# A change to a kernel

A Trainium2 kernel in raw Bass. Each change is traced through the code before it is run; then its result is given, and at the end why.

## The inputs

From the reference program:

~~~python
D_MODEL = 1024
BATCH = 1
SEQ = 1024
DEPTH = 2
N_A = max(1, DEPTH // 2)
N_B = DEPTH - N_A
D_CONV = D_MODEL
CONV_K = 3
N_HEADS = 16
HEAD_DIM = D_MODEL // N_HEADS
D_ATTN = N_HEADS * HEAD_DIM
Q_BLOCK = 128
EPS = 1e-6
DEPTH_2 = 1
N_MIXERS = 2
N_MEM = 256
MIX_WIDTH = D_MODEL
MEM_HEADS = 4
MEM_WIDTH = MIX_WIDTH // 4
MEM_HEAD_DIM = MEM_WIDTH // MEM_HEADS
MAIN_WIDTH = MIX_WIDTH - MEM_WIDTH
MLA_HEADS = 12
QK_NOPE = 64
QK_ROPE = 32
V_HEAD = MAIN_WIDTH // MLA_HEADS
Q_LORA = (3 * D_MODEL) // 8
KV_LORA = D_MODEL // 4
ROPE_THETA = 10000.0
FNET_GROUPS = 4
FNET_GROUP_DIM = MAIN_WIDTH // FNET_GROUPS
MLA_IN = Q_LORA + KV_LORA + QK_ROPE + MEM_WIDTH + MIX_WIDTH
FNET_IN = MAIN_WIDTH + MEM_WIDTH + MIX_WIDTH
_drawn_inputs = setup_inputs
def setup_inputs(seed=0):
    out = dict(first_inputs(seed))
    for name, value in second_inputs(seed + 1).items():
        if name != "x":
            out[name + "_2"] = value
    return out
def setup_inputs(seed=0):
    import zlib
    import numpy as np
    out = dict(_drawn_inputs(seed))
    spreads = {}
    factors = {'a_mod_b': 3.899,
     'a_norm_g': 3.713,
     'kv_mod_b': 8.0,
     'kv_norm_g': 8.0,
     'b_mod_b': 8.0,
     'b_norm_g': 8.0,
     'final_norm_g': 2.879,
     'norm_g_l0_2': 8.0,
     'q_norm_g_l0_2': 8.0,
     'kv_norm_g_l0_2': 8.0,
     'mem_norm_g_l0_2': 8.0,
     'final_norm_g_2': 2.791}
    for name, (base, spread) in spreads.items():
        noise = np.random.default_rng([zlib.crc32(name.encode()), seed]).standard_normal(out[name].shape)
        drawn = base * np.exp(spread * noise) if base else spread * noise
        out[name] = __import__('jax').numpy.asarray(drawn.astype(out[name].dtype))
    for name, factor in factors.items():
        out[name] = (out[name] * factor).astype(out[name].dtype)
    return out
~~~

## The kernel

This version passes the check below. Parts that the changes do not touch are left out, as marked.

~~~python
import math
from contextlib import ExitStack
import numpy as np
import concourse.bass as bass
import concourse.mybir as mybir
F32 = mybir.dt.float32
F32R = mybir.dt.float32r
I32 = mybir.dt.int32
ALU = mybir.AluOpType
ACT = mybir.ActivationFunctionType
AX = mybir.AxisListType
P = 128
D = 1024
KT = D // P
TOK = 1024
HALF = 512
EPS = 1e-6
HEAD = 64
SB_HEADS = 16
MLA_HEADS = 12
ROPE = 32
RH = ROPE // 2
MEM_HEADS = 4
N_MEM = 256
Q_LORA_T = 3
KV_LORA_T = 2
GATE0 = 8
L0_COLS = [0, 128, 256, 384, 512, 640, 672, 800] + [928 + P * j for j in range(8)]
STAGES = [("a_in", 32), ("a_out", 8), ("kv", 16), ("qz", 16), ("b_out", 8), ("l0", 16),
          ("uq", 9), ("ukv", 12), ("mem", 4), ("l0_out", 8)]
FIRST = {}
_n = 0
for _name, _count in STAGES:
    FIRST[_name] = _n
    _n += _count
CHUNKS = _n
COUNT = dict(STAGES)
KTILES = {"uq": Q_LORA_T, "ukv": KV_LORA_T}
VECTORS = [("c", 8), ("a_b", 24), ("kv_b", 16), ("b_b", 24), ("a_g", 8), ("kv_g", 8), ("b_g", 8),
           ("f1_g", 8), ("l0_g", 8), ("q_g", 3), ("ckv_g", 2), ("mem_g", 8), ("f2_g", 8),
           ("conv", 24), ("freq", 1)]
COL = {}
_n = 0
for _name, _count in VECTORS:
    COL[_name] = _n
    _n += _count
NVEC = _n
TWO_PI = 2.0 * math.pi
C1 = 6.28125
C2 = float(np.float32(np.round((TWO_PI - C1) * 2.0 ** 23) / 2.0 ** 23))
C3 = TWO_PI - C1 - C2
MAGIC = 1.5 * 2.0 ** 23
PI_F = float(np.nextafter(np.float32(math.pi), np.float32(0)))
SLOT_W = TOK + 4
LOOP = True
def repeat(eng, first, end, body):
    if LOOP and end - first > 1:
        with eng.Fori(first, end) as i:
            body(i)
    else:
        for i in range(first, end):
            body(i)
def build(nc, wall, vecs, xT, mod_a, mod_rest, pos, memT, out):
    ctx = ExitStack()
    def sb(name, shape, dt=F32):
        return ctx.enter_context(nc.sbuf_tensor(name, shape, dt))
    def sem(name):
        return ctx.enter_context(nc.semaphore(name))
    def dram(name, shape):
        return nc.dram_tensor(name, shape, F32, kind="Internal").ap()
    y_d = dram("y_d", [KT, P, TOK])
    kv_d = dram("kv_d", [2 * D, TOK])
    qz_d = dram("qz_d", [2 * D, TOK])
    o_d = dram("o_d", [D, TOK])
    l0_d = dram("l0_d", [16 * P, TOK])
    q2_d = dram("q2_d", [9 * P, TOK])
    qr_d = dram("qr_d", [2, MLA_HEADS * RH, TOK])
    kr_d = dram("kr_d", [ROPE, TOK])
    kv2_d = dram("kv2_d", [MLA_HEADS * P, TOK])
    mkv_d = dram("mkv_d", [4 * P, N_MEM])
    br_d = dram("br_d", [D, TOK])
    cs_d = dram("cs_d", [2, 6 * RH, TOK])
    with ctx:
        R = sb("R", [P, KT * TOK])
        HH = sb("HH", [P, KT * TOK], F32R)
        HL = sb("HL", [P, KT * TOK], F32R)
        WST = sb("WST", [P, 2, D])
        WH = sb("WH", [P, 2, D], F32R)
        WL = sb("WL", [P, 2, D], F32R)
        ACC = sb("ACC", [P, 6, TOK])
        XS = sb("XS", [P, 3, TOK])
        SC = sb("SC", [P, 4, SLOT_W])
        QH = sb("QH", [P, 2, TOK], F32R)
        QL = sb("QL", [P, 2, TOK], F32R)
        VV = sb("VV", [P, TOK], F32R)
        VS = sb("VS", [P, 2, TOK], F32R)
        IDF = sb("IDF", [P, P])
        IDR = sb("IDR", [P, P], F32R)
        ONE = sb("ONE", [P, P])
        LATER = sb("LATER", [P, P])
        VEC = sb("VEC", [P, NVEC])
        CS = sb("CS", [P, KT])
        MOD = sb("MOD", [P, 64])
        GS = sb("GS", [P, 24])
        SM = sb("SM", [P, 4, 8])
        COLS = sb("COLS", [P, 8, 4])
        PS = ctx.enter_context(nc.psum_tensor("PS", [P, 8, HALF], F32))
# ... lines 108 to 145 left out
        tr_done = sem("tr_done")
        th_done = sem("th_done")
# ... lines 148 to 160 left out
        def rk(k):
            return R[:, bass.ds(k * TOK, TOK)]
        def hk(h, k, n=TOK):
            return h[:, k * TOK:k * TOK + n]
        def two(ap):
            return ap.rearrange("p (a b) -> p a b", a=2)
        def chunk_psum(par, ntok=TOK):
            return PS[:, 2 * par:2 * par + 2, :] if ntok == TOK else PS[:, 2 * par, 0:ntok]
        def like(ap, ntok=TOK):
            return two(ap) if ntok == TOK else ap
        def vcol(name, k=0, n=1):
            return VEC[:, COL[name] + k:COL[name] + k + n]
        def work(s, n=TOK):
            return SC[:, s, 0:n]
        def xs(s, n=TOK, rows=P):
            return XS[0:rows, s, 0:n]
        def tiles(t):
            return t.rearrange("(m p) n -> m p n", p=P)
        def mem_tile(k):
            return ACC[:, 4 + k // 4, (k % 4) * N_MEM:(k % 4 + 1) * N_MEM]
        def wall_at(g):
            return wall[bass.ds(g, 1)].rearrange("a p n -> (a p) n")
        XSN = {}
        at = [0, 0, 0]
        def plan(stage, slots, dmas=None):
            for n, s in enumerate(slots):
                at[s] += 16 * (dmas[n] if dmas else 1)
                XSN[stage, n] = (s, at[s])
# ... lines 189 to 200 left out
        def xs_count(stage, n0, per, i):
            s, c = XSN[stage, n0]
            if (stage, n0 + per) not in XSN:
                return s, c
            return s, c + (XSN[stage, n0 + per][1] - c) * i
# ... lines 206 to 211 left out
        for name, kts in [("a_in", 8), ("kv", 8), ("qz", 8), ("b_out", 8), ("x3", 8), ("l0", 8),
                          ("uq", 3), ("ukv", 2), ("mem", 8), ("l0_out", 8)]:
            T0[name] = tb
            tb += kts
        SQ, STAT, sq = {}, {}, 0
        for n, (name, c) in enumerate([("a_in", 8), ("kv", 8), ("x3", 8), ("l0", 8), ("uq", 3),
                                       ("ukv", 2), ("mem", 8), ("final", 8)]):
            SQ[name], STAT[name] = (sq, c, sq + n), n
            sq += c
        ES0, es = {}, [0, 0]
        for name in ("kv", "qz", "l0", "uq", "ukv", "mem"):
            ES0[name] = tuple(es)
            for m in range(COUNT[name]):
                es[m % 2] += 16
        ES_END = tuple(es)
        G0 = {"b_out": 0, "l0_out": 64}
        TABLE_STEPS = 18
        ROPE_STEPS = 6
        class Pass:
            def __init__(self, name, heads, rows, causal, scale, nk):
                self.name, self.heads, self.rows, self.causal = name, heads, rows, causal
                self.scale, self.nk, self.stacked = scale, nk, rows == HEAD
                self.nkt = [(t + 1 if causal else nk // P) for t in range(8)]
                self.halves = [(n + 3) // 4 for n in self.nkt]
                self.vsteps = (nk // P + 3) // 4
                self.before = [sum(self.halves[:t]) for t in range(8)]
                self.per = sum(self.halves)
        sbk = Pass("sb", SB_HEADS, HEAD, True, 1.0 / math.sqrt(HEAD), TOK)
        mla = Pass("mla", MLA_HEADS, HEAD + ROPE, False, 1.0 / math.sqrt(HEAD + ROPE), TOK)
        mmx = Pass("memory", MEM_HEADS, HEAD, False, 1.0 / math.sqrt(HEAD), N_MEM)
        heads = th = tl = soft = 0
        for a in (sbk, mla, mmx):
            a.head0, a.th0, a.tl0, a.soft0 = heads, th, tl, soft
            heads += a.heads
            th += a.heads * a.per
            tl += a.heads * (a.per + a.vsteps)
            soft += 0 if a.causal else 8 * a.heads
        def th_count(a, h, t, half):
            return a.th0 + h * a.per + a.before[t] + half + 1
        def tl_count(a, h, t, half, last=False):
            n = a.tl0 + h * (a.per + a.vsteps) + a.vsteps + a.before[t] + half + 1
            return n + (a.vsteps if t == 7 and not last else 0)
        def v_count(a, h, step, first=False):
            if first:
                return a.tl0 + step + 1
            return a.tl0 + (h - 1) * (a.per + a.vsteps) + a.vsteps + a.before[7] + step + 1
        def heads_of(eng, a, body):
            body(0, 0, True, False)
            body(1, 1, False, False)
            def pair(i):
                for j in range(2):
                    body(2 * i + j, j, False, False)
            repeat(eng, 1, a.heads // 2 - 1, pair)
            body(a.heads - 2, 0, False, False)
            body(a.heads - 1, 1, False, True)
        def keys_by_queries(H, a, t, half):
            lo, hi = 4 * half, min(a.nkt[t], 4 * half + 4)
            hf, q = t // 4, (t % 4) * P
            v = H[:, 4096 * hf:4096 * hf + 4096].rearrange("p (k q) -> p k q", q=HALF)
            return v[:, lo:hi, q:q + P], hi - lo
        def v_parity(a, step, j, first=False):
            if first:
                return (a.tl0 + step) % 2
            odd = (a.per + a.vsteps) % 2
            return (a.tl0 + odd * (1 - j) + a.vsteps + a.before[7] + step) % 2
        def parity(a, t, half, j=0, last=False):
            odd = (a.per + a.vsteps) % 2
            extra = a.vsteps if t == 7 and not last else 0
            return (a.tl0 + odd * j + a.vsteps + a.before[t] + half + extra) % 2
        block = ctx.enter_context(nc.Block())
        @block.sync
        def _(sp):
            def xs_load(slot, dst, src):
                sp.dma_start(dst, src).then_inc(xs_loaded[slot], 16)
            def load_chunk(g, par):
                sp.wait_ge(w_lo, g - 1)
                sp.dma_start(WST[:, par, :], wall_at(g)).then_inc(w_loaded[par], 16)
            def stream(first, end):
                if (end - first) % 2:
                    load_chunk(first, first % 2)
                    first += 1
                def pair(i):
                    for j in range(2):
                        load_chunk(first + 2 * i + j, (first + j) % 2)
                repeat(sp, 0, (end - first) // 2, pair)
# ... lines 297 to 309 left out
            def a_in(c, first):
                def mod_tile(i):
                    slot, _ = XSN["mod_rest", i]
                    if first and i < 3:
                        sp.wait_ge(tab_stored, 32)
                    else:
                        sp.wait_ge(mod_acc, 16 + 6 * c + i - 2)
                    xs_load(slot, xs(slot),
                            mod_rest[bass.ds(6 * c + i, 1)].rearrange("a p n -> (a p) n"))
                for i in range(4):
                    load_chunk(4 * c + i + 2, i % 2)
                    if i == 1 and not first:
                        sp.wait_ge(y_ready, c)
                        sp.dma_start(y_d[bass.ds(c - 1, 1)].rearrange("a p n -> (a p) n"), work(2))\
# ... lines 324 to 339 left out
            def rows(t, r, n):
                return t[bass.ds(r, n), :]
            def load_head(a, h):
                g = 3 * (a.head0 + h)
                sp.wait_ge(qk_lo, g - 2 if not (isinstance(h, int) and h == 0) else g)
                if a is mla:
                    xs_load(0, XS[0:HEAD, 0, :], rows(q2_d, HEAD * h, HEAD))
# ... lines 347 to 349 left out
                else:
                    for s in range(2):
                        xs_load(0, XS[HEAD * s:HEAD * s + HEAD, 0, :],
                                rows(qz_d, HEAD * h, HEAD) if a is sbk else
                                rows(l0_d, 6 * P + HEAD * h, HEAD))
                sp.wait_ge(qk_lo, g - 1 if not (isinstance(h, int) and h == 0) else g)
                if a is mla:
                    xs_load(1, XS[0:HEAD, 1, :], rows(kv2_d, P * h, HEAD))
# ... lines 358 to 363 left out
                for s in range(2):
# ... lines 365 to 367 left out
                    xs_load(2, XS[HEAD * s:HEAD * s + HEAD, 2, 0:a.nk], src)
            def store_out(a, h, hf, row0, dst):
                sp.wait_ge(oo_done, 2 * (a.head0 + h) + hf + 1)
                sp.dma_start(dst[bass.ds(row0 + HEAD * h, HEAD), hf * HALF:(hf + 1) * HALF],
                             ACC[0:HEAD, 2 + hf, 0:HALF]).then_inc(o_stored[hf], 16)
            def attend(a, dst, row0):
                load_head(a, 0)
                def head(h, j, first, last):
                    if not last:
                        load_head(a, h + 1)
                    if not first:
                        store_out(a, h - 1, 1, row0, dst)
                    store_out(a, h, 0, row0, dst)
                heads_of(sp, a, head)
                store_out(a, a.heads - 1, 1, row0, dst)
            def load_product(stage, name, product, gate0, gate_d, stored):
                for s in range(2):
                    sp.wait_ge(o_stored[s], 16 * stored)
                for k in range(8):
                    if k >= 2:
                        sp.wait_ge(t_ready, T0[name] + k - 1)
                    sp.dma_start(work(k % 2), gate_d[gate0 + k]).then_inc(gate_loaded[k % 2], 16)
                    if k >= 3:
                        sp.wait_ge(h_ready, H0[name] + k - 2)
                    xs_load(k % 3, xs(k % 3), product[k * P:(k + 1) * P, :])
# ... lines 393 to 407 left out
            for b in range(3):
# ... lines 409 to 416 left out
                for s in range(2):
                    sp.wait_ge(rope_seq, ROPE_STEPS * b + 3 * s + 3)
                    dst = kr_d[RH * s:RH * s + RH, :] if b == 2 else \
                        qr_d[s][6 * RH * b:6 * RH * b + n, :]
                    sp.dma_start(dst, SC[0:n, 2 + s, 0:TOK]).then_inc(rope_stored[s], 16)
            for k in range(KV_LORA_T):
                if k == 0:
# ... lines 424 to 449 left out
            def lo_chunk(g, par):
                pool.wait_ge(w_hi, g + 1)
                gp.tensor_tensor(WL[:, par, :], WST[:, par, :], WH[:, par, :].bitcast(F32),
                                 ALU.subtract).then_inc(w_lo, 1)
            def lo_chunks(first, end):
                if (end - first) % 2:
                    lo_chunk(first, first % 2)
                    first += 1
                def pair(i):
                    for j in range(2):
                        lo_chunk(first + 2 * i + j, (first + j) % 2)
                repeat(pool, 0, (end - first) // 2, pair)
# ... lines 462 to 485 left out
            def lo_heads(a):
                lo_head(a, 0, 0)
                heads_of(pool, a, lambda h, j, first, last:
                         None if last else lo_head(a, h + 1, 1 - j))
# ... lines 490 to 498 left out
        def _(act):
            sc = nc.scalar
            def stage(name, bodies, round_next=True):
                g0, n = FIRST[name], COUNT[name]
                def step(body, m, j, half, last):
                    g, par = g0 + m, (g0 + j) % 2
                    if round_next or not last:
                        act.wait_ge(w_loaded[1 - par], 16 * (half + par + 1))
                        act.wait_ge(chunk_done, g)
                        sc.activation(WH[:, 1 - par, :], WST[:, 1 - par, :], ACT.Copy)\
                            .then_inc(w_hi, 1)
                    body(m, j, g, par)
                begin = 0
                for end, body in bodies:
                    def pair(i, last=False):
                        for j in range(2):
                            step(body, 2 * i + j, j, (g0 + j) // 2 + i, last and j == 1)
# ... lines 516 to 526 left out
            def first_chunk(g):
                act.wait_ge(w_loaded[g % 2], 16 * (g // 2 + 1))
                sc.activation(WH[:, g % 2, :], WST[:, g % 2, :], ACT.Copy).then_inc(w_hi, 1)
            def store_chunk(name, dst, func=ACT.Copy, ntok=TOK):
                def body(m, j, g, par):
                    act.wait_ge(chunk_done, g + 1)
                    act.wait_ge(es_stored[j], ES0[name][j] + 8 * (m - j))
                    sc.activation(like(work(j, ntok), ntok), chunk_psum(par, ntok), func)\
                        .then_inc(psum_freed, 1)
                    act.wait_ge(psum_freed, g + 1)
                    act.dma_start(dst[bass.ds(m, 1)].rearrange("a p n -> (a p) n"),
                                  work(j, ntok)).then_inc(es_stored[j], 16)
                return body
            def squares(name, k, src, ntok=TOK):
                act.wait_ge(acc_done, SQ[name][2] + k)
                sc.activation(work(k % 2, ntok), src, ACT.Square).then_inc(sq_done, 1)
            def rstd(name):
                act.wait_ge(stat_dve, 2 * STAT[name] + 2)
                sc.activation(SM[:, 2, :], SM[:, 1, :], ACT.Sqrt).then_inc(stat_act, 1)
            def hi_tiles(name, kts, src, shift=None, ntok=TOK, xs_stage=None, t_wait=True):
                for k in range(kts):
                    if t_wait:
# ... lines 549 to 554 left out
                    if shift is None:
                        sc.activation(hk(HH, k, ntok), src(k), ACT.Copy).then_inc(hi_ready, 1)
                    else:
                        sc.activation(hk(HH, k, ntok), src(k), ACT.Identity, bias=shift(k))\
                            .then_inc(hi_ready, 1)
            act.wait_ge(vec_loaded, 16)
            sc.activation(CS[:], vcol("c", 0, 8), ACT.Silu).then_inc(silu_c, 1)
            for k in range(8):
                act.wait_ge(x_loaded[k], 16)
# ... lines 564 to 567 left out
            for n in range(2):
                act.wait_ge(tab_seq, 2 + 7 * (n + 1))
                sc.activation(XS[0:6 * RH, 1 + n, :], SC[0:6 * RH, 3, 0:TOK], ACT.Sin)\
                    .then_inc(sin_done, 1)
                act.wait_ge(sin_done, n + 1)
                act.dma_start(cs_d[1 - n], XS[0:6 * RH, 1 + n, :]).then_inc(tab_stored, 16)
            def a_in(c):
                for i in range(4):
                    g, par = 4 * c + i, i % 2
                    act.wait_ge(w_loaded[1 - par], 16 * (2 * c + (i + 1) // 2 + 1))
                    act.wait_ge(chunk_done, g)
                    sc.activation(WH[:, 1 - par, :], WST[:, 1 - par, :], ACT.Copy).then_inc(w_hi, 1)
                    if i == 0:
                        act.wait_ge(chunk_done, g + 1)
                        sc.activation(two(work(0)), chunk_psum(par), ACT.Copy)\
                            .then_inc(psum_freed, 1)
                    if i == 3:
                        act.wait_ge(chunk_done, g + 1)
                        act.wait_ge(psum_freed, g)
                        sc.activation(two(work(3)), chunk_psum(par), ACT.Silu)\
                            .then_inc(psum_freed, 1)
            a_in(0)
            repeat(act, 1, 8, a_in)
            hi_tiles("a_out", 8, lambda k: xs(k % 3), xs_stage="y", t_wait=False)
            def out_squares(stat):
                def body(m, j, g, par):
                    act.wait_ge(psum_freed, g + 1)
                    act.wait_ge(acc_done, SQ[stat][2] + m)
                    sc.activation(work(j), rk(m), ACT.Square).then_inc(sq_done, 1)
                return body
            stage("a_out", [(8, out_squares("kv"))])
# ... lines 599 to 602 left out
            stage("qz", [(8, store_chunk("qz", tiles(qz_d))),
                         (16, store_chunk("qz", tiles(qz_d), ACT.Silu))], round_next=False)
            def hi_head(a, h, j, which):
                n = 3 * h + which
                s, c = xs_count(a.name, which, 3, h)
                act.wait_ge(xs_loaded[s], c)
                if which == 2:
                    if not (isinstance(h, int) and h == 0):
                        act.wait_ge(tr_done, v_count(a, h - 1, a.vsteps - 1,
                                                     isinstance(h, int) and h == 1))
                    sc.activation(VV[:, 0:a.nk], xs(2, a.nk), ACT.Copy).then_inc(qk_hi, 1)
                    return
                if not (isinstance(h, int) and h < 2):
                    act.wait_ge(s_done, 8 * (a.head0 + h - 1))
                r = P if a.stacked else a.rows
                if which == 0:
                    sc.activation(QH[0:r, j, :], xs(0, TOK, r), ACT.Copy).then_inc(qk_hi, 1)
                else:
                    sc.activation(WH[0:r, j, 0:a.nk], xs(1, a.nk, r), ACT.Copy).then_inc(qk_hi, 1)
            def scores_in(t, n):
                if n <= HALF:
                    return PS[:, 2 * (t % 2), 0:n]
                return PS[:, 2 * (t % 2):2 * (t % 2) + 2, :].rearrange("p a b -> p (a b)")[:, 0:n]
            def prob(a, h, t):
                u = 8 * (a.head0 + h) + t
                n = a.nkt[t] * P
                if a.causal:
                    act.wait_ge(s_done, u + 1)
                    sc.activation(SC[:, t % 4, 0:n], scores_in(t, n), ACT.Sigmoid, scale=-a.scale)\
                        .then_inc(e_done, 1)
                else:
                    act.wait_ge(nb_done, a.soft0 + 8 * h + t + 1)
                    sc.activation(SC[:, t % 4, 0:n], scores_in(t, n), ACT.Exp, scale=a.scale,
                                  bias=COLS[:, t, 1:2], accum_out=COLS[:, t, 2:3])\
                        .then_inc(e_done, 1)
            def hi_tile(a, h, j, t, last):
                for half in range(a.halves[t]):
                    dst, n = keys_by_queries(HH, a, t, half)
                    act.wait_ge(tr_done, tl_count(a, h, t, half, last))
                    src = PS[:, 4 + parity(a, t, half, j, last), 0:n * P].rearrange("p (k q) -> p k q", q=P)
                    sc.activation(dst, src, ACT.Copy).then_inc(th_done, 1)
            def lower(a, h, hf):
                act.wait_ge(av_done, 2 * (a.head0 + h) + hf + 1)
                act.wait_ge(oo_done, 2 * (a.head0 + h))
                sc.activation(ACC[0:HEAD, hf, 0:HALF], PS[HEAD:P, 6 + hf, :], ACT.Copy)\
                    .then_inc(ob_done, 1)
            def attend(a):
                for w in range(3):
                    hi_head(a, 0, 0, w)
                ahead = 2 if a.causal else 1
                for t in range(ahead):
                    prob(a, 0, t)
                def head(h, j, first, last):
                    for t in range(8):
                        if t + ahead < 8:
                            prob(a, h, t + ahead)
                        elif not last:
                            prob(a, h + 1, t + ahead - 8)
                        if t == 0 and not first:
                            lower(a, h - 1, 0)
                        hi_tile(a, h, j, t, last)
                        if t == 4 and not first:
                            lower(a, h - 1, 1)
                        if t in (1, 2, 3) and not last:
                            hi_head(a, h + 1, 1 - j, t - 1)
                heads_of(act, a, head)
                for hf in range(2):
                    lower(a, a.heads - 1, hf)
            attend(sbk)
            act.wait_ge(chunk_done, FIRST["b_out"])
            first_chunk(FIRST["b_out"])
            hi_tiles("b_out", 8, lambda k: xs(k % 3))
            stage("b_out", [(8, out_squares("x3"))])
            rstd("x3")
            for k in range(8):
                act.wait_ge(t_ready, T0["x3"] + k + 1)
                squares("l0", k, rk(k))
            rstd("l0")
            hi_tiles("l0", 8, lambda k: xs(k % 3))
            stage("l0", [(8, store_chunk("l0", tiles(l0_d))),
                         (16, store_chunk("l0", tiles(l0_d), ACT.Silu))])
            for k in range(Q_LORA_T):
                s, c = XSN["uq", k]
                act.wait_ge(xs_loaded[s], c)
                squares("uq", k, xs(k))
            rstd("uq")
            hi_tiles("uq", Q_LORA_T, lambda k: xs(k))
            stage("uq", [(9, store_chunk("uq", tiles(q2_d)))])
            for k in range(KV_LORA_T):
                s, c = XSN["ukv", k]
                act.wait_ge(xs_loaded[s], c)
                if k == 0:
# ... lines 695 to 705 left out
            hi_tiles("mem", 8, mem_tile, ntok=N_MEM)
            stage("mem", [(4, store_chunk("mem", tiles(mkv_d), ntok=N_MEM))], round_next=False)
            for s in range(2):
                act.wait_ge(es_stored[s], ES_END[s])
# ... lines 710 to 713 left out
            hi_tiles("l0_out", 8, lambda k: xs(k % 3))
            stage("l0_out", [(8, out_squares("final"))], round_next=False)
            rstd("final")
        @block.vector
        def _(dve):
            v = nc.vector
            def sum_clear(name):
                v.memset(work(2), 0.0).then_inc(acc_done, 1)
            def sum_add(name, m, j, ntok=TOK):
                q0, _, a0 = SQ[name]
                dve.wait_ge(sq_done, q0 + m + 1)
                dve.wait_ge(acc_done, a0 + m + 1)
                v.tensor_tensor(work(2, ntok), work(2, ntok), work(j, ntok), ALU.add)\
                    .then_inc(acc_done, 1)
            def stats(name, size, ntok=TOK):
                n, s = ntok // P, STAT[name]
                dve.wait_ge(stat_mm, 2 * s + 1)
                v.tensor_scalar(SM[:, 0, 0:n], PS[:, 4, 0:n], 1.0 / size, EPS, ALU.mult, ALU.add)\
                    .then_inc(stat_dve, 1)
                dve.wait_ge(stat_dve, 2 * s + 1)
                v.reciprocal(SM[:, 1, 0:n], SM[:, 0, 0:n]).then_inc(stat_dve, 1)
                dve.wait_ge(stat_mm, 2 * s + 2)
            def rstd_rows(ntok=TOK):
                return PS[:, 5:7, :] if ntok == TOK else PS[:, 5, 0:ntok]
            def normed(name, kts, src, tmp, gain, shift=None, ntok=TOK):
                def scaled(k):
                    if H0[name] + k >= 3:
                        dve.wait_ge(h_ready, H0[name] + max(0, k - 2))
                    v.scalar_tensor_tensor(out=like(tmp(k), ntok), in0=like(src(k), ntok),
                                           scalar=gain(k), in1=rstd_rows(ntok), op0=ALU.mult,
                                           op1=ALU.mult).then_inc(t_ready, 1)
                for k in range(min(2, kts)):
                    scaled(k)
                for k in range(kts):
                    dve.wait_ge(hi_ready, H0[name] + k + 1)
                    if shift is None:
                        v.tensor_tensor(hk(HL, k, ntok), tmp(k), hk(HH, k, ntok).bitcast(F32),
                                        ALU.subtract).then_inc(h_ready, 1)
                    else:
# ... lines 753 to 757 left out
            def mod_add(n, grp, kt, slot, count, first):
                dve.wait_ge(xs_loaded[slot], count)
                if first:
                    dve.wait_ge(acc_clear, 1 if isinstance(n, int) and n < 16 else 2)
                else:
                    dve.wait_ge(mod_acc, n - (1 if isinstance(n, int) and n < 16 else 5))
                v.scalar_tensor_tensor(out=ACC[:, grp, :], in0=xs(slot), scalar=kt,
                                       in1=ACC[:, grp, :], op0=ALU.mult, op1=ALU.add)\
                    .then_inc(mod_acc, 1)
# ... lines 767 to 818 left out
            def a_in(c, first):
                def mods(i0):
                    for i in range(i0, i0 + 3):
                        slot, _ = XSN["mod_rest", i]
                        count = XSN["mod_rest", i][1] + 32 * c
                        mod_add(16 + 6 * c + i, i, CS[:, bass.ds(c, 1)], slot, count, first)
# ... lines 825 to 843 left out
                v.tensor_tensor(t, t, work(3), ALU.mult).then_inc(y_ready, 1)
            a_in(0, True)
            repeat(dve, 1, 8, lambda c: a_in(c, False))
            dve.wait_ge(mod_mm, 2)
            v.tensor_tensor(MOD[:, 16:64], PS[:, 7, 0:48], vcol("a_b", 16, 48), ALU.add)\
                .then_inc(mod_ready, 1)
            dve.wait_ge(mod_ready, 3)
# ... lines 851 to 854 left out
            def lo_tiles(name, stage):
                for k in range(8):
                    dve.wait_ge(hi_ready, H0[name] + k + 1)
                    v.tensor_tensor(hk(HL, k), xs(k % 3), hk(HH, k).bitcast(F32), ALU.subtract)\
                        .then_inc(h_ready, 1)
            def out_chunks(name, stat, gate):
                g0, n = FIRST[name], COUNT[name]
                def pair(i):
                    for j in range(2):
                        m, par = 2 * i + j, (g0 + j) % 2
                        dve.wait_ge(chunk_done, g0 + m + 1)
                        v.scalar_tensor_tensor(out=two(rk(m)), in0=chunk_psum(par),
                                               scalar=gate(m), in1=two(rk(m)), op0=ALU.mult,
                                               op1=ALU.add).then_inc(psum_freed, 1)
                        sum_add(stat, m, j)
                repeat(dve, 0, n // 2, pair)
# ... lines 871 to 877 left out
            normed("qz", 8, rk, lambda k: xs(k % 3), lambda k: GS[:, 16 + k:17 + k],
                   lambda k: MOD[:, 40 + k:41 + k])
            def row_max(a, h, t):
                u = 8 * (a.head0 + h) + t
                s = a.soft0 + 8 * h + t
                dve.wait_ge(s_done, u + 1)
                src = PS[:, 2 * (t % 2):2 * (t % 2) + 2, :] if a.nk > HALF else \
                    PS[:, 2 * (t % 2), 0:a.nk]
                v.reduce_max(COLS[:, t, 0:1], src, AX.XY if a.nk > HALF else AX.X)\
                    .then_inc(m_done, 1)
                dve.wait_ge(m_done, s + 1)
                v.tensor_scalar(COLS[:, t, 1:2], COLS[:, t, 0:1], -a.scale, None, ALU.mult)\
                    .then_inc(nb_done, 1)
            def probs(a, h, t):
                u = 8 * (a.head0 + h) + t
                n = a.nkt[t] * P
                if a.causal:
                    dve.wait_ge(e_done, u + 1)
                    v.memset(SC[:, t % 4, n:n + 1], 1.0).then_inc(scan_done, 1)
                    s = SC[:, t % 4, 0:n]
                    v.tensor_tensor_scan(s[:, ::-1], s[:, ::-1], ACC[:, 5, TOK - n:][:, ::-1], 1.0,
                                         ALU.mult, ALU.max).then_inc(scan_done, 1)
                    dve.wait_ge(scan_done, 2 * u + 2)
                    v.tensor_tensor(s, SC[:, t % 4, 1:n + 1], s, ALU.subtract).then_inc(p_done, 1)
                else:
                    dve.wait_ge(e_done, u + 1)
                    v.reciprocal(COLS[:, t, 3:4], COLS[:, t, 2:3]).then_inc(rc_done, 1)
                    dve.wait_ge(rc_done, a.soft0 + 8 * h + t + 1)
                    v.tensor_scalar(SC[:, t % 4, 0:n], SC[:, t % 4, 0:n], COLS[:, t, 3:4], None,
                                    ALU.mult).then_inc(p_done, 1)
            def lo_half(a, h, j, t, half, last):
                hi, n = keys_by_queries(HH, a, t, half)
                lo, _ = keys_by_queries(HL, a, t, half)
                dve.wait_ge(th_done, th_count(a, h, t, half))
                src = PS[:, 4 + parity(a, t, half, j, last), 0:n * P].rearrange("p (k q) -> p k q", q=P)
                v.tensor_tensor(lo, src, hi.bitcast(F32), ALU.subtract).then_inc(tl_done, 1)
            def v_tiles(a, h, j, first=False):
                for step in range(a.vsteps):
                    n = min(HALF, a.nk - HALF * step)
                    c = v_count(a, h, step, first)
                    dve.wait_ge(tr_done, c)
                    v.tensor_copy(VS[:, j, HALF * step:HALF * step + n],
                                  PS[:, 4 + v_parity(a, step, j, first), 0:n].bitcast(F32R))\
                        .then_inc(tl_done, 1)
            def output(a, h, hf):
                g = a.head0 + h
                dve.wait_ge(ob_done, 2 * g + hf + 1)
                dve.wait_ge(o_stored[hf], 16 * g)
                v.tensor_tensor(ACC[0:HEAD, 2 + hf, 0:HALF], PS[0:HEAD, 6 + hf, :],
                                ACC[0:HEAD, hf, 0:HALF], ALU.add).then_inc(oo_done, 1)
            def attend(a):
                v_tiles(a, 0, 0, True)
                if a.causal:
                    probs(a, 0, 0)
                else:
                    row_max(a, 0, 0)
                    row_max(a, 0, 1)
                    probs(a, 0, 0)
                def head(h, j, first, last):
                    for t in range(8):
                        nxt = (h, t + 1) if t < 7 else (h + 1, 0)
                        nxt2 = (h, t + 2) if t < 6 else (h + 1, t - 6)
                        if t < 7 or not last:
                            probs(a, *nxt)
                        if t == 7 and not last:
                            v_tiles(a, h + 1, 1 - j)
                        if t == 0 and not first:
                            output(a, h - 1, 0)
                        lo_half(a, h, j, t, 0, last)
                        if not a.causal and (t < 6 or not last):
                            row_max(a, *nxt2)
                        if a.halves[t] == 2:
                            lo_half(a, h, j, t, 1, last)
                        if t == 4 and not first:
                            output(a, h - 1, 1)
                heads_of(dve, a, head)
                for hf in range(2):
                    output(a, a.heads - 1, hf)
            v.memset(ACC[:, 5, 0:TOK - P], 0.0).then_inc(acc_clear, 1)
            v.tensor_copy(ACC[:, 5, TOK - P:], LATER[:]).then_inc(acc_clear, 1)
            dve.wait_ge(acc_clear, 5)
            attend(sbk)
            def products(name, stage):
                def product(k):
                    s, c = XSN[stage, k]
                    dve.wait_ge(xs_loaded[s], c)
                    dve.wait_ge(gate_loaded[k % 2], G0[name] + 16 * (k // 2 + 1))
                    v.tensor_tensor(xs(k % 3), xs(k % 3), work(k % 2), ALU.mult)\
                        .then_inc(t_ready, 1)
                product(0)
                for k in range(8):
                    if k + 1 < 8:
                        product(k + 1)
                    dve.wait_ge(hi_ready, H0[name] + k + 1)
                    v.tensor_tensor(hk(HL, k), xs(k % 3), hk(HH, k).bitcast(F32), ALU.subtract)\
                        .then_inc(h_ready, 1)
            products("b_out", "bo")
            sum_clear("x3")
# ... lines 976 to 1037 left out
        def _(pe):
            t_ = nc.tensor
            def mod_columns(groups, done):
                for grp in range(groups):
                    for f in range(8):
                        last = t_.matmul(PS[:, 7, 8 * grp + f:8 * grp + f + 1],
                                         ACC[:, grp, f * P:(f + 1) * P], ONE[:, 0:1],
                                         start=True, stop=True)
                last.then_inc(mod_mm, 1)
# ... lines 1047 to 1060 left out
            def chunk(name, g, par, first, ntok=TOK):
                kts = KTILES.get(name, KT)
                pe.wait_ge(w_lo, g + 1)
                if not (isinstance(g, int) and g < 2):
                    pe.wait_ge(psum_freed, g - 1)
                for hf in range(1 if ntok < TOK else 2):
                    n = min(ntok, HALF)
                    dst = PS[:, 2 * par + hf, 0:n]
                    for k in range(kts):
                        if first and hf == 0:
                            pe.wait_ge(h_ready, H0[name] + k + 1)
                        w = slice(k * P, (k + 1) * P)
                        h = slice(k * TOK + hf * HALF, k * TOK + hf * HALF + n)
                        for i, (a, b) in enumerate(((WH, HH), (WL, HH), (WH, HL))):
                            last = t_.matmul(dst, a[:, par, w], b[:, h], start=(k == 0 and i == 0),
                                             stop=(k == kts - 1 and i == 2))
                last.then_inc(chunk_done, 1)
            def project(name, ntok=TOK):
                g0, n = FIRST[name], COUNT[name]
                for m in range(2):
                    chunk(name, g0 + m, (g0 + m) % 2, m == 0, ntok)
                def pair(i):
                    for j in range(2):
                        chunk(name, g0 + 2 * i + j, (g0 + j) % 2, False, ntok)
                repeat(pe, 1, n // 2, pair)
                if n % 2:
                    chunk(name, g0 + n - 1, (g0 + n - 1) % 2, False, ntok)
            def scores(a, h, j, t, start=False):
                g = a.head0 + h
                u = 8 * g + t
                if t == 0:
                    pe.wait_ge(qk_lo, 3 * g + 2)
                if not (isinstance(u, int) and u < 2):
                    pe.wait_ge(e_done, u - 1)
                n = a.nkt[t] * P
                q = slice(t * P, (t + 1) * P)
                terms = ((QH, WH), (QH, WL)) if a.stacked else ((QH, WH), (QL, WH), (QH, WL))
                r = P if a.stacked else a.rows
                for b in range((n + HALF - 1) // HALF):
                    w = min(HALF, n - b * HALF)
                    for i, (x, y) in enumerate(terms):
                        last = t_.matmul(PS[:, 2 * (t % 2) + b, 0:w], x[0:r, j, q],
                                         y[0:r, j, b * HALF:b * HALF + w],
                                         start=(i == 0), stop=(i == len(terms) - 1))
                last.then_inc(s_done, 1)
            def bank_free(c):
                if not (isinstance(c, int) and c <= 2):
                    pe.wait_ge(tl_done, c - 2)
            def transpose_v(a, h, j, first=False):
                g = a.head0 + h
                pe.wait_ge(qk_lo, 3 * g + 3)
                for step in range(a.vsteps):
                    bank_free(v_count(a, h, step, first))
                    for k in range(4 * step, min(4 * step + 4, a.nk // P)):
                        last = t_.transpose(
                            PS[:, 4 + v_parity(a, step, j, first),
                               (k % 4) * P:(k % 4 + 1) * P].bitcast(F32R),
                            VV[:, k * P:(k + 1) * P], IDR[:])
                    last.then_inc(tr_done, 1)
            def transpose_p(a, h, j, t, half, last_head):
                g = a.head0 + h
                if half == 0:
                    pe.wait_ge(p_done, 8 * g + t + 1)
                bank_free(tl_count(a, h, t, half, last_head))
                for k in range(4 * half, min(4 * half + 4, a.nkt[t])):
                    last = t_.transpose(PS[:, 4 + parity(a, t, half, j, last_head),
                                           (k % 4) * P:(k % 4 + 1) * P],
                                        SC[:, t % 4, k * P:(k + 1) * P], IDF[:])
                last.then_inc(tr_done, 1)
            def values(a, h, j, hf, part, last_head=False):
                g = a.head0 + h
                n = a.nkt[4 * hf + 3]
                each = (n + 3) // 4
                if part == 0:
                    t, half = 4 * hf + 3, a.halves[4 * hf + 3] - 1
                    pe.wait_ge(tl_done, tl_count(a, h, t, half, last_head))
                    if not (isinstance(h, int) and g == 0):
                        pe.wait_ge(oo_done, 2 * g + hf - 1)
                for k in range(each * part, min(n, each * part + each)):
                    c0 = max(0, k * P - hf * HALF) if a.causal else 0
                    for i, H in enumerate((HH, HL)):
                        base = 4096 * hf + HALF * k
                        last = t_.matmul(PS[:, 6 + hf, c0:HALF], VS[:, j, k * P:(k + 1) * P],
                                         H[:, base + c0:base + HALF], start=(k == 0 and i == 0),
                                         stop=(k == n - 1 and i == 1))
                    if k == n - 1:
                        last.then_inc(av_done, 1)
            def attend(a):
                transpose_v(a, 0, 0, True)
                scores(a, 0, 0, 0)
                scores(a, 0, 0, 1)
                def head(h, j, first, last):
                    for t in range(8):
                        if t == 7 and not last:
                            transpose_v(a, h + 1, 1 - j)
                        transpose_p(a, h, j, t, 0, last)
                        if t < 6:
                            scores(a, h, j, t + 2)
                        elif not last:
                            scores(a, h + 1, 1 - j, t - 6)
                        if a.halves[t] == 2:
                            transpose_p(a, h, j, t, 1, last)
                        if t >= 4:
                            values(a, h, j, 0, t - 4, last)
                        elif not first:
                            values(a, h - 1, 1 - j, 1, t)
                heads_of(pe, a, head)
                for part in range(4):
                    values(a, a.heads - 1, (a.heads - 1) % 2, 1, part, True)
            pe.wait_ge(consts, 4)
            pe.wait_ge(mod_acc, 16)
            mod_columns(2, 1)
            stats("a_in")
            project("a_in")
            pe.wait_ge(mod_acc, 16 + 48)
            mod_columns(6, 2)
            project("a_out")
            stats("kv")
            project("kv")
            project("qz")
            pe.wait_ge(consts_r, 1)
            pe.wait_ge(psum_freed, FIRST["b_out"])
            attend(sbk)
            project("b_out")
            stats("x3")
            stats("l0")
            project("l0")
# ... lines 1188 to 1198 left out
def kernel(**inputs):
# ... lines 1200 to 1202 left out
    def chunks(w, cols):
        kt = w.shape[0] // P
        t = np.stack([w[:, c:c + P] for c in cols]).reshape(len(cols), kt, P, P)
        t = t.transpose(0, 2, 1, 3).reshape(len(cols), P, kt * P)
        full = np.zeros((len(cols), P, D), w.dtype)
        full[:, :, :kt * P] = t
        return full
# ... lines 1210 to 1219 left out
    def columns(vec):
        return vec.reshape(-1, P).T
    freq = (1.0 / (np.float32(10000.0) ** (np.arange(0, ROPE, 2, dtype=np.float32) / np.float32(ROPE))))
    vecs = np.concatenate([
# ... lines 1224 to 1228 left out
        np.tile(freq.astype(np.float32), P // RH)[:, None]], axis=1)
# ... lines 1230 to 1239 left out
    arrays = {k: np.ascontiguousarray(v) for k, v in arrays.items()}
    nc = bacc.Bacc("TRN2", target_bir_lowering=False, num_devices=1)
    args = [nc.dram_tensor(k, v.shape, mybir.dt.from_np(v.dtype), kind="ExternalInput").ap()
            for k, v in arrays.items()]
    out = nc.dram_tensor("out", (KT, P, TOK), F32, kind="ExternalOutput").ap()
# ... lines 1245 to 1249 left out
~~~

## The check

Each version is built for the chip and then run in the instruction-level simulator with its race detector on. The run must end, and the outputs must be finite and agree with the reference within bounds. A version can fail by a data race, a semaphore race, a deadlock, NaN or inf, wrong values, a read of memory that it has not written, or a refusal by the build. The simulator fills memory that was never written with NaN and refuses most reads of bytes that still belong to an earlier tile.

## Change 1, to the kernel above

~~~diff
--- before.py
+++ after.py
@@ -53,6 +53,7 @@
 PI_F = float(np.nextafter(np.float32(math.pi), np.float32(0)))
 SLOT_W = TOK + 4
 LOOP = True
+ORDER = {True: (False, '0p1', (1, 2, 3), 3, 2), False: (True, 'p01', (1, 2, 3), 2, 1)}
 def repeat(eng, first, end, body):
     if LOOP and end - first > 1:
         with eng.Fori(first, end) as i:
@@ -236,6 +237,9 @@
                 self.vsteps = (nk // P + 3) // 4
                 self.before = [sum(self.halves[:t]) for t in range(8)]
                 self.per = sum(self.halves)
+                self.s_ahead = ORDER[causal][3]
+                self.p_ahead = ORDER[causal][4]
+                self.order = ORDER[causal]
         sbk = Pass("sb", SB_HEADS, HEAD, True, 1.0 / math.sqrt(HEAD), TOK)
         mla = Pass("mla", MLA_HEADS, HEAD + ROPE, False, 1.0 / math.sqrt(HEAD + ROPE), TOK)
         mmx = Pass("memory", MEM_HEADS, HEAD, False, 1.0 / math.sqrt(HEAD), N_MEM)
@@ -635,12 +639,12 @@
                     sc.activation(SC[:, t % 4, 0:n], scores_in(t, n), ACT.Exp, scale=a.scale,
                                   bias=COLS[:, t, 1:2], accum_out=COLS[:, t, 2:3])\
                         .then_inc(e_done, 1)
-            def hi_tile(a, h, j, t, last):
-                for half in range(a.halves[t]):
-                    dst, n = keys_by_queries(HH, a, t, half)
-                    act.wait_ge(tr_done, tl_count(a, h, t, half, last))
-                    src = PS[:, 4 + parity(a, t, half, j, last), 0:n * P].rearrange("p (k q) -> p k q", q=P)
-                    sc.activation(dst, src, ACT.Copy).then_inc(th_done, 1)
+            def hi_tile(a, h, j, t, half, last):
+                dst, n = keys_by_queries(HH, a, t, half)
+                act.wait_ge(tr_done, tl_count(a, h, t, half, last))
+                src = PS[:, 4 + parity(a, t, half, j, last), 0:n * P]
+                sc.activation(dst, src.rearrange("p (k q) -> p k q", q=P), ACT.Copy)\
+                    .then_inc(th_done, 1)
             def lower(a, h, hf):
                 act.wait_ge(av_done, 2 * (a.head0 + h) + hf + 1)
                 act.wait_ge(oo_done, 2 * (a.head0 + h))
@@ -649,22 +653,27 @@
             def attend(a):
                 for w in range(3):
                     hi_head(a, 0, 0, w)
-                ahead = 2 if a.causal else 1
-                for t in range(ahead):
+                for t in range(a.s_ahead):
                     prob(a, 0, t)
                 def head(h, j, first, last):
                     for t in range(8):
-                        if t + ahead < 8:
-                            prob(a, h, t + ahead)
-                        elif not last:
-                            prob(a, h + 1, t + ahead - 8)
                         if t == 0 and not first:
                             lower(a, h - 1, 0)
-                        hi_tile(a, h, j, t, last)
+                        nxt = (h, t + a.s_ahead) if t + a.s_ahead < 8 else \
+                            (h + 1, t + a.s_ahead - 8)
+                        for step in a.order[1]:
+                            if step == "p" and (t + a.s_ahead < 8 or not last):
+                                prob(a, *nxt)
+                            if step == "0":
+                                hi_tile(a, h, j, t, 0, last)
+                            if step == "1" and a.halves[t] == 2:
+                                hi_tile(a, h, j, t, 1, last)
                         if t == 4 and not first:
                             lower(a, h - 1, 1)
-                        if t in (1, 2, 3) and not last:
-                            hi_head(a, h + 1, 1 - j, t - 1)
+                        if t in a.order[2] and not last:
+                            for w in range(3):
+                                if a.order[2][w] == t:
+                                    hi_head(a, h + 1, 1 - j, w)
                 heads_of(act, a, head)
                 for hf in range(2):
                     lower(a, a.heads - 1, hf)
@@ -927,25 +936,26 @@
                                 ACC[0:HEAD, hf, 0:HALF], ALU.add).then_inc(oo_done, 1)
             def attend(a):
                 v_tiles(a, 0, 0, True)
-                if a.causal:
-                    probs(a, 0, 0)
-                else:
-                    row_max(a, 0, 0)
-                    row_max(a, 0, 1)
-                    probs(a, 0, 0)
+                if not a.causal:
+                    for t in range(a.s_ahead):
+                        row_max(a, 0, t)
+                for t in range(a.p_ahead):
+                    probs(a, 0, t)
                 def head(h, j, first, last):
+                    def ahead(t, n):
+                        return (h, t + n) if t + n < 8 else (h + 1, t + n - 8)
                     for t in range(8):
-                        nxt = (h, t + 1) if t < 7 else (h + 1, 0)
-                        nxt2 = (h, t + 2) if t < 6 else (h + 1, t - 6)
-                        if t < 7 or not last:
-                            probs(a, *nxt)
                         if t == 7 and not last:
                             v_tiles(a, h + 1, 1 - j)
                         if t == 0 and not first:
                             output(a, h - 1, 0)
+                        if a.order[0] and (t + a.p_ahead < 8 or not last):
+                            probs(a, *ahead(t, a.p_ahead))
                         lo_half(a, h, j, t, 0, last)
-                        if not a.causal and (t < 6 or not last):
-                            row_max(a, *nxt2)
+                        if not a.order[0] and (t + a.p_ahead < 8 or not last):
+                            probs(a, *ahead(t, a.p_ahead))
+                        if not a.causal and (t + a.s_ahead < 8 or not last):
+                            row_max(a, *ahead(t, a.s_ahead))
                         if a.halves[t] == 2:
                             lo_half(a, h, j, t, 1, last)
                         if t == 4 and not first:
@@ -1147,17 +1157,17 @@
                         last.then_inc(av_done, 1)
             def attend(a):
                 transpose_v(a, 0, 0, True)
-                scores(a, 0, 0, 0)
-                scores(a, 0, 0, 1)
+                for t in range(a.s_ahead):
+                    scores(a, 0, 0, t)
                 def head(h, j, first, last):
                     for t in range(8):
                         if t == 7 and not last:
                             transpose_v(a, h + 1, 1 - j)
                         transpose_p(a, h, j, t, 0, last)
-                        if t < 6:
-                            scores(a, h, j, t + 2)
+                        if t + a.s_ahead < 8:
+                            scores(a, h, j, t + a.s_ahead)
                         elif not last:
-                            scores(a, h + 1, 1 - j, t - 6)
+                            scores(a, h + 1, 1 - j, t + a.s_ahead - 8)
                         if a.halves[t] == 2:
                             transpose_p(a, h, j, t, 1, last)
                         if t >= 4:
~~~

### Trace

1. The hunks in order.
 - `ORDER`: causal gets `(False, '0p1', (1,2,3), 3, 2)`, non-causal gets `(True, 'p01', (1,2,3), 2, 1)`.
 - `Pass`: `s_ahead`, `p_ahead` and `order` are stored. sbk has 3 and 2; mla and mmx have 2 and 1.
 - ScalarE `hi_tile`: now one half per call. Touches banks 4 and 5, HH, `tr_done`, `th_done`.
 - ScalarE `attend`: `s_ahead` probs in the prologue. In trip 0, `lower` comes first, then the steps of `order[1]`. Touches SC slots, banks 0-3, COLS, `e_done`, `th_done`.
 - VectorE `attend`: prologue of row_max and probs; `v_tiles` and `output` now precede `probs`, and `probs` goes before or after `lo_half(t,0)`. Touches SC, COLS, HL, VS, `nb_done`, `p_done`, `tl_done`.
 - TensorE `attend`: scores run `s_ahead` tiles ahead. Touches banks 0-3, `s_done`.

2. Causal scores, three ahead: are banks 0-3 free? `scores` writes `PS[:, 2 * (t % 2) + b, ...]` after `pe.wait_ge(e_done, u - 1)`, that is, once prob u-2, the last reader of that bank pair, has finished. In the prologue u=0 and 1 skip the wait, and u=2 waits for e_done 1. ScalarE supplies that with `prob(a, 0, 0)`, which needs only s_done 1. Trip 0 issues scores(3), which waits for e_done 2, also supplied in the prologue. At trip 7, scores(h+1,2) needs prob(h+1,0), which ScalarE issues at trip 5. The e_done wait closes this.

3. Causal SC slots: does prob(t+3) overwrite slot (t-1)%4 too early? `prob` waits `s_done, u + 1`. TensorE issues scores(t+3) after `transpose_p(a, h, j, t, 0, last)`, hence after both halves of t-1. The Trainium skill (TensorE page) states that matmuls start and complete in program order, and a transpose is a matmul in transpose mode, so s_done for t+3 implies that the reads of slot t-1 are over. At trip 0, prob(3) takes slot 3; at trip 1, prob(4) takes slot 0 after tile 0's transposes; at trip 7, prob(h+1,2) takes slot 2 after tile 6's. VectorE's writes to the slot precede `p_done`, which the transposes wait for. No overlap.

4. Causal cycle between VectorE, ScalarE and TensorE? Trip t on VectorE is lo_half(t,0), probs(t+2), lo_half(t,1). On ScalarE it is hi_tile(t,0), prob(t+3), hi_tile(t,1). lo_half(t,0) needs th_done from hi_tile(t,0), which needs transpose_p(t,0), which needs p_done for t. probs(t) ran at trip t-2, or in the prologue for t=0 and 1. probs(t+2) needs prob(t+2), issued by ScalarE at trip t-1 or in the prologue. prob(t+3) needs scores(t+3), which needs only prob(t+1). Every edge points backwards, so there is no cycle here.

5. Causal head boundary: `lower(a, h - 1, 0)` now stands before the prob. It waits for av_done of values(h-1, half 0), whose last part TensorE issues at trip 7 of the previous head, and for oo_done 2g, which VectorE gave at trip 4 of that head. `v_tiles(h+1)` at trip 7 needs transpose_v, which TensorE issues first in that trip; its `bank_free` needs at most lo_half(6,1). hi_head(h+1) at trips 1 and 2 precedes the first prob(h+1,0) at trip 5. lo_head and part of load_head are left out and not judged. The printed lines give no cycle.

6. tl and th counts: does the split of `hi_tile` change any order? In both passes ScalarE still does half 0 before half 1, and VectorE at t=7 does v_tiles before lo_half, matching TensorE's transpose_v before transpose_p. `th_count`, `tl_count` and the bank parity therefore stay valid.

7. Non-causal prologue, mla: TensorE issues scores 0 and 1. VectorE runs `row_max(a, 0, 0)`, `row_max(a, 0, 1)`, then `probs(a, 0, 0)`. Relative to soft0, nb_done reaches 2. ScalarE runs prob(0) and prob(1), whose waits are nb_done 1 and 2. Both are met, and e_done advances by 2. The prologue runs through.

8. Non-causal trip 0, ScalarE: with order `'p01'` the first step is "p", and `nxt` is (0, 0+2). `prob(a, 0, 2)` takes the else branch and waits `act.wait_ge(nb_done, a.soft0 + 8 * h + t + 1)` = soft0 + 3. Only after it does "0" issue `hi_tile(a, h, j, 0, 0, last)`. Who gives the third nb_done?

9. Non-causal trip 0, VectorE: `order[0]` is True, so `probs(a, 0, 1)` runs first; its e_done is there from the prologue. Next is `lo_half(a, h, j, 0, 0, last)`, waiting `dve.wait_ge(th_done, th_count(a, h, t, half))` = th0 + 1. Only after that comes `row_max(a, *ahead(0, 2))`, the row_max(2) that increments nb_done to soft0 + 3. The sole increment of th_done is in `hi_tile`, and the sole increment of nb_done is in `row_max`.

10. Can anything break that ring? ScalarE waits at prob(2) for nb_done soft0+3. VectorE waits at lo_half(0,0) for th_done th0+1, which ScalarE gives only after prob(2). The Trainium skill (PSUM page) calls the ScalarE and VectorE queues strict FIFO, so neither can take its later instruction first. TensorE cannot help: scores(2) may finish, having e_done for prob(0), but s_done only satisfies row_max's own wait, and row_max is queued behind lo_half. Could th_done already stand at th0+1? The causal pass ends at exactly mla.th0, one per half, so no.

11. Was the ring absent before? The old ScalarE code had `ahead = 2 if a.causal else 1`, so trip 0 issued prob(1), needing soft0 + 2, which VectorE's prologue gives. The change makes it 2 through `s_ahead`, while row_max(t+2) keeps its place after lo_half(t,0). mmx has the same `order` and would meet the same ring in its own trip 0.

12. Remaining places: prob(t+2) in SC slot (t+2)%4 follows scores(t+2), which is behind transpose_p(t,0) and so behind all of tile t-2; COLS is indexed by t over eight columns. Neither is unsafe, though neither matters once the engines stop.

13. Weighing. The causal pass should run through, its riskiest access being prob(t+3) into slot (t-1)%4, ordered by s_done. The first non-causal pass, mla, is then expected to stop at head 0, trip 0, on every schedule: ScalarE on nb_done, VectorE on th_done, with the other engines backing up behind them. The forecast is a deadlock.

Verdict before the run: it deadlocks (chance of passing: 2 in 100).

### Result

The version deadlocked.

~~~text
DeadlockException: Deadlock detected!
simulate(): machine quiescent with 58 timeline(s) still parked — deadlock:
  core 0 I-1061: parked on SemWait { wait: SyncWait { sync_type: semaphore, id: 129, ant_name: Some("qk_hi"), wait_mode: sem_ge_imm, wait_value: Some(52), wait_reg: None }, receive_overhead_ns: 35 }
  core 0 I-2673: parked on SemWait { wait: SyncWait { sync_type: semaphore, id: 133, ant_name: Some("nb_done"), wait_mode: sem_ge_imm, wait_value: Some(3), wait_reg: None }, receive_overhead_ns: 8 }
[cut]
~~~

## Trying a fix

Steps 8 to 10 found this fault: I-2673, parked on `nb_done` for 3, is step 8's `prob(a, 0, 2)`. The `qk_hi` wait for 52, I-1061, is downstream, for mla head 1. Setting `'0p1'` supplies `hi_tile` first and mends mmx through the same tuple.

~~~diff
--- before.py
+++ after.py
@@ -54,5 +54,5 @@
 SLOT_W = TOK + 4
 LOOP = True
-ORDER = {True: (False, '0p1', (1, 2, 3), 3, 2), False: (True, 'p01', (1, 2, 3), 2, 1)}
+ORDER = {True: (False, '0p1', (1, 2, 3), 3, 2), False: (True, '0p1', (1, 2, 3), 2, 1)}
 def repeat(eng, first, end, body):
     if LOOP and end - first > 1:
~~~

`hi_tile(t,0)` now precedes `prob(t+2)`, so `lo_half(t,0)` and then `row_max(t+2)` can finish before `prob` needs them. `hi_tile(t,1)` follows, as does `lo_half(t,1)` on VectorE. Look-ahead, counts, parities and space stay the same. `scores(t+2)` follows both halves of tile t-2, which covers the SC slot. The remaining risk is a hazard in left-out lines around the mla or memory pass. A pass is expected. Chance of passing: 92 in 100.

The patched version passed the check.

The run confirms that with `'0p1'` the mla and memory passes both run through; the patched version was not run on a chip. The patch cures the fault. It gives up the change's placing of the non-causal `prob` ahead of half 0's `hi_tile`, but keeps the look-ahead of 2. By the code, moving `row_max` before `lo_half(t,0)` would keep `'p01'`; no run tested that. Calling I-1061 "downstream" likely holds, but rests on left-out lines.

## Why change 1 failed

The rule is that an in-order engine must not wait for an increment whose producer is itself waiting for something later in that engine's queue. It comes from the code together with the PSUM page of the Trainium skill. Before the change, `ahead` was 1 there, so trip 0 needed only the two `nb_done` increments of the prologue. A chip would hang as well: both queues are in order and no other increment exists.

The trace in hindsight. Steps 8 to 10 decided it, and they hold. The count behind step 10 is mla.th0 = 16·12 = 192, where the causal pass ends.

Step 4's "needs only prob(t+1)" is too narrow: TensorE's queue also holds `scores(t+3)` behind `transpose_p(t,0)`, with its waits on `p_done` and `tl_done`. Those waits look back to earlier work as well, so the step's conclusion stands.

Step 5 left `lo_head` and part of `load_head` unjudged. That doubt closes for the simulated run, since the first run reached mla, after the causal pass, and the patched version ran to the end. Step 11's claim that mmx would meet the same ring follows from the code but was never run: the first run stopped in mla, and the patched version gives mmx `'0p1'`.

To carry over. When a change raises how far one in-order engine runs ahead, or reorders its work, check for the first loop trip, for a middle one and for the one that crosses into the next head that each producer it waits on issues that increment before its own wait on the consumer's later work. Do this separately for each pass with its own lookahead.
